# A change to a kernel

A Trainium2 kernel in Tile. Each change is traced through the code before it is run; then its result is given, and at the end why.

## The inputs

From the reference program:

~~~python
D_MODEL = 1024
BATCH = 1
SEQ = 512
DEPTH = 2
GRID_W = 64
CTX_LEN = 256
HEAD_DIM = 64
ROPE_THETA = 10000.0
Q_BLOCK = 128
RMS_EPS = 1e-6
H_A = 8
NOPE_A = 64
ROPE_A = 32
V_A = 64
Q_LORA = 384
KV_LORA = 256
H_B = 8
KV_B = 2
G_B = H_B // KV_B
AB_IN = Q_LORA + KV_LORA + ROPE_A + H_B * HEAD_DIM + 2 * KV_B * HEAD_DIM
AB_OUT = H_A * V_A + H_B * HEAD_DIM
H_C = 16
WIN_R = 8
WIN_C = 16
C_WIDTH = H_C * HEAD_DIM
N_GROUPS = 4
EXPERTS_PER_GROUP = 8
N_EXPERTS = N_GROUPS * EXPERTS_PER_GROUP
TOP_K = 2
D_EXPERT = 512
MOE_BLOCK = 128
N_EVEN = (DEPTH + 1) // 2
N_ODD = DEPTH // 2
RET_HEADS = 4
RET_HEAD_DIM = 128
RET_CHUNK = 128
DSA_HEADS = 8
DSA_HEAD_DIM = 64
DSA_PATTERNS = ((128, 1), (512, 4), (2048, 16))
DSA_BLOCK = 128
T5_BUCKETS = 32
T5_MAX_DIST = 2048
MLSTM_HEADS = 4
MLSTM_HEAD_DIM = 256
MLSTM_CHUNK = 128
MLSTM_CONV = 4
D_FF = 2816
FFN_CONV = 3
LN_EPS = 1e-5
DEEPNORM_ALPHA = (2.0 * DEPTH) ** 0.25
DEEPNORM_BETA = (8.0 * DEPTH) ** -0.25
N_ODD_2 = DEPTH // 2
def setup_inputs(seed=0):
    out = dict(first_inputs(seed))
    for name, value in second_inputs(seed + 1).items():
        if name != "x":
            out[name + "_2"] = value
    return out
def setup_inputs(seed=0):
    import zlib
    import numpy as np
    out = dict(_drawn_inputs(seed))
    spreads = {}
    factors = {'norm_mix': 2.919,
     'mla_q_norm': 5.634,
     'mla_kv_norm': 3.095,
     'gqa_q_norm': 6.619,
     'gqa_k_norm': 6.248,
     'na_rpb': 8.0,
     'moe_b_rg': 8.0,
     'moe_b_re': 4.073,
     'rel_bias_2': 6.45,
     'odd_conv_w_2': 5.348,
     'ffn_conv_b_2': 8.0}
    for name, (base, spread) in spreads.items():
        noise = np.random.default_rng([zlib.crc32(name.encode()), seed]).standard_normal(out[name].shape)
        drawn = base * np.exp(spread * noise) if base else spread * noise
        out[name] = __import__('jax').numpy.asarray(drawn.astype(out[name].dtype))
    for name, factor in factors.items():
        out[name] = (out[name] * factor).astype(out[name].dtype)
    return out
~~~

## The kernel

This version passes the check below. Parts that the changes do not touch are left out, as marked.

~~~python
import math
from contextlib import ExitStack, contextmanager
import numpy as np
import concourse.bass as bass
from concourse import mybir
F32 = mybir.dt.float32
F32R = mybir.dt.float32r
BF = mybir.dt.bfloat16
I32 = mybir.dt.int32
U32 = mybir.dt.uint32
AF = mybir.ActivationFunctionType
ALU = mybir.AluOpType
AX = mybir.AxisListType
PSUM = bass.MemoryType.PSUM
DRAM = bass.MemoryType.DRAM
P = 128
D = 1024
S = 512
CTX = 256
GW = 64
GR = 8
NE = 32
DE = 512
DFF = 2816
EPS = 1e-6
LNE = 1e-5
ALPHA = (2.0 * 2) ** 0.25
# ... lines 28 to 33 stand in the diff
    return ap.bitcast(F32)
class Pinned:
    def __init__(self, tc, eng):
        self.tc, self.eng = tc, eng
    def __getattr__(self, name):
        fn = getattr(self.eng, name)
        def call(*a, **k):
            return self.tc.keep_in_program_order(fn(*a, **k))
        return call
class InOrder:
    def __init__(self, tc, nc):
# ... lines 45 to 49 left out
class Ker:
    def __init__(self, tc, I, C, out, es):
        self.tc, self.nc, self.I, self.C, self.out = tc, tc.nc, I, C, out
# ... lines 53 to 57 left out
        self.dr = es.enter_context(self.pool(name="dr", bufs=1, space=DRAM))
        self.xp = es.enter_context(self.pool(name="xp", bufs=1))
        self.ident = self.const("ident", [P, P])
# ... lines 61 to 74 left out
    def banks(self):
        if not self.p8:
            self.p8 = self.es.enter_context(self.pool(name="p8", bufs=8, space=PSUM))
        return self.p8
    def pool(self, **k):
        if k.get("space") is not DRAM:
            k["reuse_waits"] = "tile"
        return self.tc.tile_pool(**k)
    def pad(self, es, n, side=None):
        self.npad = getattr(self, "npad", 0) + 1
        es.enter_context(self.pool(name=f"pad{self.npad}", bufs=1, side=side)).tile([P, n // 4], F32, name="pad")
    def const(self, name, shape, pool=None, dt=F32, tag=None):
        t = (pool or self.cp).tile(shape, dt, name=f"c_{name}", tag=tag or f"c_{name}", bufs=1)
        self.nc.scalar.dma_start(t, self.C[name])
        return t
    def rows(self, pool, ap, n, tag, bufs=None, eng=None):
# ... lines 91 to 111 left out
    def wchunk(self, src, pool=None, new=False, raw=None):
        if self.pre and not new:
            return self.pre.pop(0)
        if raw is None:
            raw = self.wraw(src)
        w = (pool or self.hlp).tile([P, 2] + list(src.shape[1:]), F32R, name="wh", tag="wh")
        hi, lo = w[:, 0], w[:, 1]
        keep = self.tc.keep_in_program_order if new else (lambda i: i)
        keep(self.nc.scalar.copy(hi, raw))
        keep((self.lo_eng or self.nc.vector).tensor_sub(lo, raw, f(hi)))
        return hi, lo
# ... lines 123 to 137 left out
    def dense_t(self, feat, tiles, w, evac, ps, pool, loads=None):
        ws = {}
        pre, n = self.hlp, self.nh + len(self.pre)
        with ExitStack() as es:
# ... lines 142 to 147 left out
            late = len(self.pre) == 4
            chunks(0)
            if not late:
                chunks(4)
            self.tiles_t(feat, tiles, ws, evac, ps, pool, loads, late and (lambda: chunks(4)))
    def tiles_t(self, feat, tiles, ws, evac, ps, pool, loads, more):
# ... lines 154 to 156 left out
        def half(t, c0):
            a = ps.tile([P, 512], F32, name="acc", tag="b")
            for k in range(8):
                hi, lo = ws[c0, k // 2 * 2]
                self.mm3(a, h[t][0][:, k, :], h[t][1][:, k, :], hi[:, k % 2, :], lo[:, k % 2, :], k == 0, k == 7)
            evac(t, c0, 512, a)
        tiles = list(tiles)
# ... lines 164 to 166 left out
        for grp in [tiles[:2]] + [[t] for t in tiles[2:]]:
# ... lines 168 to 171 left out
            if more:
                more()
                more = None
# ... lines 175 to 177 left out
    def warm(self, ps, src, n):
        a = ps.tile([P, 512], F32, name="warm", tag="b")
        for _ in range(n):
            self.tc.keep_in_program_order(self.nc.tensor.matmul(a, self.ident, src, start=True, stop=True))
    def split(self, hi, lo, src):
        self.nc.scalar.copy(hi, src)
        self.nc.vector.tensor_sub(lo, src, f(hi))
    def mm3(self, ps, ah, al, bh, bl, first, last):
        mm = self.nc.tensor.matmul
        mm(ps, ah, bh, start=first, stop=False)
        mm(ps, ah, bl, start=False, stop=False)
        mm(ps, al, bh, start=False, stop=last)
    def dense_s(self, hh, hl, tiles, w, K, groups, evac, ps, ck=2, lead=None, fill=()):
        KT = K // P
        fill = iter(fill)
        late = []
        def done(*a):
            late.append(evac(*a))
            while len(late) > 1:
                r = late.pop(0)
                if r:
                    r()
        for gi, grp in enumerate(groups):
            if not (lead and gi == 0):
                acc = {(c0, t): ps.tile([P, 512], F32, name="acc", tag="b") for (c0, n) in grp for t in tiles}
            def part(c0, n, t, k0, hi, lo):
                for k in range(hi.shape[1]):
                    kk = k0 + k
                    self.mm3(acc[c0, t][:, :n], hh[:, kk, t * P:(t + 1) * P], hl[:, kk, t * P:(t + 1) * P],
                             hi[:, k, :], lo[:, k, :], kk == 0, kk == KT - 1)
            def load(c0, n, k0, kn):
                return self.wchunk(w[k0 * P:(k0 + kn) * P, c0:c0 + n].rearrange("(k p) f -> p k f", p=P))
            if lead and gi == 0:
                ws = [(c0, n, k0, *load(c0, n, k0, min(ck, KT - k0))) for (c0, n) in grp for k0 in range(0, KT, ck)]
                acc = {}
                for t in tiles:
                    lead(t)
                    for (c0, n) in grp:
                        acc[c0, t] = ps.tile([P, 512], F32, name="acc", tag="b")
                        for (c1, n, k0, hi, lo) in ws:
                            if c1 == c0:
                                part(c0, n, t, k0, hi, lo)
                        done(t, c0, n, acc[c0, t][:, :n])
                continue
            for k0 in range(0, KT, ck):
                kn = min(ck, KT - k0)
                ws = []
                for (c0, n) in grp:
                    hi, lo = load(c0, n, k0, kn)
                    ws.append((c0, n, hi, lo))
                    if k0 + kn < KT:
                        for t in tiles:
                            part(c0, n, t, k0, hi, lo)
                        next(fill, lambda: None)()
                if k0 + kn == KT:
                    for t in tiles:
                        for (c0, n, hi, lo) in ws:
                            part(c0, n, t, k0, hi, lo)
                            done(t, c0, n, acc[c0, t][:, :n])
        if late[0]:
            late[0]()
    def dense_w(self, hh, hl, segs, w, K, cols, evac, ps, lead=0, part=None, step=None):
        KT = K // P
# ... lines 241 to 243 left out
        def prod(a, ws, at):
            for k in range(KT):
                self.mm3(a, ws[0][:, k, :], ws[1][:, k, :], at(hh[:, k]), at(hl[:, k]), k == 0, k == KT - 1)
# ... lines 247 to 260 left out
    def rstd(self, dst, src, inv_n, eps):
        nc = self.nc
        nc.scalar.activation(dst, src, AF.Sqrt, bias=self.eps[eps], scale=inv_n)
        nc.vector.reciprocal(dst, dst)
    def to_feat(self, src, hh, hl, t, ps, nk=8, k0=0, perm=None):
# ... lines 266 to 277 left out
        nc.scalar.activation(h if junk is None else junk, x, AF.Square, accum_out=ss)
# ... lines 279 to 293 left out
    def ada(self):
        nc = self.nc
        I = self.I
# ... lines 297 to 303 left out
    def ada_block(self, l, b, ap, ps, tag="b"):
        for p in self.ada_pieces(l, b, ap, ps, tag):
            p()
    def ada_pieces(self, l, b, ap, ps, tag, keep=None):
# ... lines 308 to 310 left out
        def tile(k):
            if k == 0:
                g["a"] = ps.tile([P, 512], F32, name="ad", tag=tag, bufs=3 if tag == "pt" else None)
                g["b"] = ap.tile([P, 512], F32, name="adab", tag="adab", bufs=1)
                nc.gpsimd.memset(g["b"], 0.0)
                for who in range(2):
                    nc.gpsimd.dma_start(self.quarters(g["b"], who), self.I["b_ada"][l, c0:c0 + 2048].rearrange("(j n) -> j n", j=4))
            for half in range(2):
                raw = self.wraw(self.I["w_ada"][l, k * P:(k + 1) * P, c0 + half * 1024:c0 + half * 1024 + 1024])
                for q in range(2):
                    j = half * 2 + q
                    nc.tensor.matmul(g["a"][j * 32:j * 32 + 32, :], self.ada_c[:, k, :], raw[:, q * 512:q * 512 + 512],
                                     start=k == 0, stop=k == 7)
            if k == 7:
                nc.vector.tensor_add(g["b"], g["b"], g["a"])
                if keep is not None:
                    keep.append(g["b"])
                    return
                for who in range(2):
                    nc.gpsimd.dma_start(self.mod[l, who, c0:c0 + 2048].rearrange("(j n) -> j n", j=4), self.quarters(g["b"], who))
# ... lines 331 to 333 left out
    def mod_rows(self, pool, l, who, i, tag, bufs=None, eng=None):
# ... lines 335 to 353 left out
    def spread2(self, pool, src, ps, tag, r0=0):
# ... lines 355 to 392 left out
    def attend(self, pool, pss, ps, groups, width, qw, fill=(), perm=None, pbufs=8, obufs=1, tbufs=3, ahead=1, sw=1024, sign=1.0):
        nc = self.nc
        fill = iter(fill)
# ... lines 396 to 435 left out
        for gi in range(len(groups) + ahead):
# ... lines 437 to 442 left out
            na, nb, i, j = len(a), len(b), 0, 0
# ... lines 444 to 467 left out
        self.nc.vector.tensor_reduce(nm, s, AX.X, ALU.max, negate=True)
    def mixer_ab(self, xO, begin=None):
        nc, tc, I = self.nc, self.tc, self.I
        NT = 6
        R = range(NT)
# ... lines 473 to 475 left out
        with ExitStack() as eo:
# ... lines 477 to 480 left out
            ea, ec = ExitStack(), ExitStack()
# ... lines 482 to 485 left out
            with ExitStack() as e3:
# ... lines 487 to 536 left out
                def evac(t, c0, n, acc):
                    dst = pA[:, t, c0:c0 + n] if c0 < 672 else pB[:, t, c0 - 672:c0 - 672 + n]
# ... lines 539 to 556 left out
                def latent(t):
                    for g0, gn in ((0, 3), (3, 2)):
# ... lines 559 to 561 left out
                        tmp = pc.tile([P, 3, P], F32, name="tmp", tag="tmp", bufs=2)
# ... lines 563 to 565 left out
                self.dense_s(hh, hl, R, I["ab_w_in"][0], D, [[(672, 384)], [(1056, 384)]], evac, ps,
                             fill=[lambda t=t: latent(t) for t in R])
# ... lines 568 to 602 left out
            with ExitStack() as e3:
# ... lines 604 to 687 left out
                early, late, ada = [], [], []
                tables = [self.rpb_tables(pp), self.dil_bias(pp, lambda: ps.tile([P, 512], F32, name="pt", tag="pt", bufs=3))]
                for t in R:
                    early += prep(t)
                    late += heads(t)
# ... lines 693 to 699 left out
                for i, p in enumerate(late):
                    steps[36 + i * 12 // len(late)].append(p)
# ... lines 702 to 707 left out
            sc = begin() if begin else None
            with ExitStack() as e1:
                pp = e1.enter_context(self.pool(name="abp", bufs=1))
                ps = e1.enter_context(self.pool(name="abps6", bufs=3, space=PSUM))
                self.pad(e1, 192, "right")
                self.weights(e1, 8, 0, "right")
                G = []
                def loads():
# ... lines 716 to 721 left out
                    if sc:
                        sc["loads"]()
                self.dense_t(lambda t, hh, hl: self.split(hh, hl, OT[:, :, t * P:(t + 1) * P]), R, I["ab_w_out"][0],
                             self.resid(pp, xO, lambda t: G[t >= 2], sc), ps, pp, loads)
        return sc
    def resid(self, pool, xO, G, sc=None):
        nc = self.nc
        def evac(t, c0, n, acc):
            tmp = pool.tile([P, 512], F32, name="rtmp", tag="rtmp", bufs=2)
            nc.vector.tensor_mul(tmp[:, :n], acc, G(t)[:, c0:c0 + n])
            nc.vector.tensor_add(xO[:, t, c0:c0 + n], xO[:, t, c0:c0 + n], tmp[:, :n])
            if sc and c0 + n == D:
                sc["tile"](t)
        return evac
    def scores(self, es, l, xO, t0, nt, who_of):
        nc, tc, I = self.nc, self.tc, self.I
        v = nc.vector
        T = nt * P
# ... lines 740 to 743 left out
        ps = es.enter_context(self.pool(name=f"mps{l}", bufs=3, space=PSUM))
        pl = es.enter_context(self.pool(name=f"mpl{l}", bufs=1, space=PSUM))
        hD = self.dr.tile([T, D], F32, name=f"hD{l}")
# ... lines 747 to 753 left out
        E = pk.tile([P, 2, nt, NE], BF, name="E")
        cb = pk.tile([P, nt, NE], BF, name="cb")
        r = pk.tile([P, 2, nt], F32, name="r")
        tri, one = (ph.tile([P, P], BF, name=n) for n in ("tri", "one"))
        gt = ph.tile([P, 4, nt], F32, name="gt")
        gx = ph.tile([P, nt, 4], F32, name="gx")
        Rm = ph.tile([P, 2, nt, P], BF, name="Rm")
        wp = pk.tile([P, 2, nt, 3], BF, name="wp")
        K = dict(E=E, cb=cb, r=r, wp=wp)
        C = {}
        def loads():
# ... lines 765 to 769 left out
            for w in who[::-1]:
                for i, x in enumerate(AB[w]):
                    nc.sync.dma_start(x, self.mod[l, w, (4 - i) * D:(5 - i) * D].partition_broadcast(P))
                v.scalar_tensor_tensor(AB[w][0], AB[w][0], 1.0, gn, ALU.add, ALU.mult)
            K["aid"] = self.const(f"aid{nt}", [P, 2, nt, 2], pk)
            C["desc"] = self.const("desc32", [P, NE], ph)
            C["iota"] = self.const("iota128", [P, P], ph)
            trf = self.const("tri", [P, P], ph)
            v.tensor_copy(tri, trf)
            nc.gpsimd.memset(one, 1.0)
        def tile(t):
            w = who_of(t)
            h = ph.tile([P, D], F32, name="mh", tag="mh", bufs=2)
            self.rms_mod_by(xO[:, t0 + t, :], AB[w][0], AB[w][1], h, hTs[t % 2].rearrange("p k t -> p (k t)"), 8)
            nc.scalar.dma_start(hD[t * P:(t + 1) * P, :], h)
            if t == nt - 1:
                self.warm(ps, xO[:, t0, 0:512], 5)
            hT = hTs[t % 2]
            for g in range(2):
                pt = ps.tile([P, 512], F32, name="pt", tag="b")
                for k in range(4):
                    nc.tensor.transpose(pt[:, k * P:(k + 1) * P], h[:, (g * 4 + k) * P:(g * 4 + k + 1) * P], self.ident)
                (nc.vector.tensor_copy if g else nc.scalar.copy)(
                    hT[:, g * 4:g * 4 + 4, :], pt.rearrange("p (k t) -> p k t", t=P))
            for k in range(8):
                nc.tensor.matmul(lgp[:, t, :], hT[:, k, :], wr[:, k, :], start=k == 0, stop=k == 7)
            if t == nt - 1:
                self.warm(ps, xO[:, t0, 0:512], 2)
            if t in ends:
                pick(ends[t], t + 1)
        ends = {nt - 3: 0, nt - 1: nt - 2}
        def pick(a, b):
# ... lines 802 to 804 left out
            def b3(ap, m):
                return ap.unsqueeze(2).broadcast_to([P, n, m])
            def row(ap, m):
                return ap.unsqueeze(1).broadcast_to([P, n, m])
# ... lines 809 to 812 left out
            v.reduce_max(gm, gl, axis=AX.X)
            def first_max(e, vals, mx, m):
# ... lines 815 to 817 left out
                v.reduce_max(x, e, axis=AX.X)
# ... lines 819 to 822 left out
            v.tensor_scalar(pen, og, -1.0, -NEG, ALU.add, ALU.mult)
            em = T3("em", NE)
            v.tensor_add(em.rearrange("p t (g e) -> p t g e", e=8), el.rearrange("p t (g e) -> p t g e", e=8),
                         pen.unsqueeze(3).broadcast_to([P, n, 4, 8]))
            v.reduce_max(m1, em, axis=AX.X)
            E0, E1 = E[:, 0, a:b], E[:, 1, a:b]
            first_max(E0, em, m1, NE)
            W = [self.marks(ph, E0, K["aid"][:, 0, a:b])]
            v.scalar_tensor_tensor(em, E0, 2 * NEG, em, ALU.mult, ALU.add)
            v.reduce_max(m2, em, axis=AX.X)
            first_max(E1, em, m2, NE)
            W.append(self.marks(ph, E1, K["aid"][:, 1, a:b]))
# ... lines 835 to 837 left out
            for t in range(a, b):
                for u in range(t):
                    nc.tensor.matmul(rv[:, t - a, :], one, cb[:, u, :], start=u == 0, stop=False)
                nc.tensor.matmul(rv[:, t - a, :], tri, cb[:, t, :], start=t == 0, stop=True)
            for k, e in enumerate((E0, E1)):
                tmp = T3("rtm", NE)
                v.tensor_mul(tmp, e, rv)
                v.reduce_sum(r[:, k, a:b], tmp, axis=AX.X)
                self.ranked(Rm[:, k, a:b], r[:, k, a:b], C["iota"])
                self.lists(sl, Rm[:, k, a:b], W[k], a == 0 and k == 0, b == nt and k == 1)
            v.tensor_sub(gx[:, a:b], gl, b3(gm, 4))
        def weights(wl):
# ... lines 850 to 853 left out
            keep(v.reduce_sum(gs, gx, axis=AX.X))
            keep(v.tensor_sub(m2, m2, m1))
            nc.scalar.activation(m2, m2, AF.Exp)
            v.scalar_tensor_tensor(gs, m2, 1.0, gs, ALU.add, ALU.mult)
# ... lines 858 to 860 left out
            for i in range(3):
                v.tensor_copy(wp[:, :, :, i], w)
                if i < 2:
                    v.tensor_sub(w, w, wp[:, :, :, i])
            sw = ps.tile([P, 512], F32, name="swp", tag="b")[:, :NE]
            for k in range(2):
                self.lists(sw, Rm[:, k], self.marks(ph, E[:, k], wp[:, k]), k == 0, k == 1)
                if k == 0:
                    self.warm(ps, xO[:, t0, 0:512], 1)
            v.tensor_copy(wl, sw)
        return dict(K=K, hD=hD, es=es, keep=keep, loads=loads, tile=tile, weights=weights, sl=sl)
    def marks(self, pool, sel, val):
        n, m, c = sel.shape[1], sel.shape[2], val.shape[2]
        W = pool.tile([P, n, c, m], BF, name="Wm", tag=f"Wm{n}{c}{m}", bufs=2 if n * c < 12 or m < NE else 1)
        (self.nc.vector if c > 2 else self.nc.gpsimd).tensor_tensor(W, sel.unsqueeze(2).broadcast_to([P, n, c, m]),
                                     val.unsqueeze(3).broadcast_to([P, n, c, m]), ALU.mult)
        return W
    def ranked(self, R, r, iota):
        n = r.shape[1]
        self.nc.vector.tensor_tensor(R, iota.unsqueeze(1).broadcast_to([P, n, P]), r.unsqueeze(2).broadcast_to([P, n, P]),
                                     ALU.is_equal)
    def lists(self, acc, R, W, first, last):
        n, c = W.shape[1], W.shape[2]
        for t in range(n):
            for i in range(c):
                self.nc.tensor.matmul(acc, R[:, t, :], W[:, t, i, :], start=first and t + i == 0,
                                      stop=last and (t, i) == (n - 1, c - 1))
    def places(self, acc, tix):
        self.nc.vector.tensor_scalar(tix, acc, BIG, None, ALU.add)
        self.nc.vector.tensor_scalar(tix, tix, 1, None, ALU.arith_shift_right)
    def both(self, dst, src, ps, off=None, ctx=None):
        n = src.shape[1]
        d = ps.tile([P, 512], F32, name="bth", tag="b")[:, :2 * n].rearrange("p (h n) -> p h n", h=2)
        for h in range(2):
            for r in (0, 64):
                self.nc.tensor.matmul(d[r:r + 64, h], self.ident[:, h * 64:h * 64 + 64], src, start=True, stop=True)
        if off is None:
            self.nc.vector.tensor_copy(dst, d)
        else:
            self.nc.vector.tensor_scalar(dst, d, 2.0, off, ALU.mult, ALU.add)
            if ctx is not None:
                self.nc.vector.tensor_scalar(ctx, d, 2.0 * CTX - BIG, None, ALU.is_lt)
    def moe(self, l, xO, t0, nt, who_of, sc=None, then=()):
        nc, tc, I = self.nc, self.tc, self.I
        T = nt * P
        if sc is None:
            sc = self.scores(ExitStack(), l, xO, t0, nt, who_of)
            sc["loads"]()
            for t in range(nt):
                sc["tile"](t)
        hD = sc["hD"]
        Y = self.dr.tile([2 * T, D], F32, name=f"Y{l}")
        tix = self.cp.tile([P, NE + NOB], I32, name="tix", tag="tix")
        eid = self.cp.tile([P, NOB + 1], I32, name="eid", tag="eid")
        with ExitStack() as e1:
            self.ahead(e1, MRING, first=8 if l else 0)
            pw = e1.enter_context(self.pool(name=f"mw{l}", bufs=1))
            wl = pw.tile([P, 2, NE + NOB], F32, name="wl")
            idx = pw.tile([P, 2, NE + NOB], I32, name="idx")
# ... lines 920 to 925 stand in the diff
                self.places(sc["sl"], tix[:, :NE])
                nc.vector.tensor_copy(slf, sc["sl"])
                sc["weights"](wlf)
# ... lines 929 to 935 stand in the diff
            ws = sorted({who_of(t) for t in range(nt)}, reverse=True)
            src = self.rows_of(pg, [self.mod[l, w, 5 * D:6 * D] for w in ws] + ([I["norm_final"]] if l else []), "gsrc")
            def gains():
                if l:
# ... lines 940 to 946 stand in the diff
                self.gain = self.spread2(px, src, ps, "gain", 0 if l else 8)
                if l == 0:
                    self.dgain = self.spread2(px, src, ps, "dgain")
                    nc.vector.tensor_sub(self.dgain, self.dgain, self.gain)
            xo = xg[NE % 3]
            slots = idx[:, :, NE:NE + 1], (wl[:, :, NE:NE + 1], None if l else ctx[:, :, NE:NE + 1]), Y, T, px, ps
            def overflow():
                nov = nc.values_load(eid[0:1, NOB:NOB + 1], min_val=0, max_val=NOB)
                ev = nc.sync.value_load(eid[0:1, 0:1], min_val=0, max_val=NE - 1)
                self.n = RING - 1
                with tc.If(nov > 0):
                    w = self.ex_load_w(l, ev)
# ... lines 959 to 965 stand in the diff
            gains()
            self.n = RING + 11
            with tc.If(nov > 1):
                with tc.For_i(1, nov, 1):
                    for a, w0 in ((tix, NE), (idx[:, 0], NE), (idx[:, 1], NE), (eid, 0), (wl[:, 0], NE), (wl[:, 1], NE),
                                  *([] if l else [(ctx[:, 0], NE), (ctx[:, 1], NE)])):
                        sh = px.tile([P, NOB - 1], a.dtype, name="sh", tag="sh")
                        nc.vector.tensor_copy(sh, a[:, w0 + 1:w0 + NOB])
                        nc.vector.tensor_copy(a[:, w0:w0 + NOB - 1], sh)
                    self.ex_load(tix[:, NE:NE + 1], xo, hD, T)
                    ev = nc.sync.value_load(eid[0:1, 0:1], min_val=0, max_val=NE - 1)
                    self.ex_block(self.ex_load_w(l, ev), xo, slots, px, ps)
        def finish(es, ps):
            es.enter_context(e3)
            py = es.enter_context(self.pool(name=f"my{l}", bufs=4, side="right"))
            y = {}
            if l:
                self.spare = lambda: pg.tile([P, D], F32, name="xg2", tag="xg2")
            def load(t):
                y[t] = py.tile([P, 2, D], F32, name="yp", tag="yp")
                self.nc.sync.dma_start(y[t], Y[2 * t * P:2 * (t + 1) * P, :].rearrange("(p k) d -> p k d", k=2))
            def add(t):
                a, x = y[t][:, 0, :], xO[:, t0 + t, :]
                self.nc.vector.tensor_add(a, a, y[t][:, 1, :])
                self.nc.vector.tensor_add(x, x, a)
# ... lines 991 to 1004 stand in the diff
            cn = ps.tile([P, 512], F32, name="cnp", tag="b")
# ... lines 1006 to 1012 stand in the diff
            v.tensor_scalar(nb, nb, -1.0, 0.0, ALU.add, ALU.max)
            nbw = T2("nbw", P, BF, NE)
            v.tensor_copy(nbw, nb.broadcast_to([NE, P]))
            tri2 = T2("tri2", 2 * NE, BF, NE)
            v.tensor_copy(tri2[:, 0:NE], tri[:NE, :NE])
            v.tensor_add(tri2[:, NE:], tri[:NE, :NE], self.ident[:NE, :NE])
            t_["nbw"], t_["tri2"] = nbw, tri2
        def blocks():
            asc = t_["iota"][:, :NOB]
            oc = ps.tile([P, 512], F32, name="ocp", tag="b")
            nc.tensor.matmul(oc[:, :2 * NE], t_["nbw"], t_["tri2"], start=True, stop=True)
            ov = T2("ov", 2 * NE)
            v.tensor_copy(ov, oc[:, :2 * NE])
            ge = px.tile([P, NOB, NE], F32, name="ge", tag="ge", bufs=1)
            v.tensor_tensor(ge, ov[:, NE:].unsqueeze(1).broadcast_to([P, NOB, NE]),
                            asc.unsqueeze(2).broadcast_to([P, NOB, NE]), ALU.is_le)
            ef = T2("ef", NOB)
# ... lines 1030 to 1042 stand in the diff
                v.tensor_copy(bl, ii)
                v.scalar_tensor_tensor(rm, bl, float(-P), hi, ALU.mult, ALU.add)
                v.tensor_scalar(neg, hi, 0.0, -1000.0, ALU.is_lt, ALU.mult)
                v.tensor_add(bl, bl, og)
                v.tensor_add(bl, bl, neg)
                W2 = px.tile([P, nt, NOB], F32, name="W2", tag="W2", bufs=1)
                v.tensor_tensor(W2, asc.unsqueeze(1).broadcast_to([P, nt, NOB]), bl.unsqueeze(2).broadcast_to([P, nt, NOB]),
                                ALU.is_equal)
                R2 = px.tile([P, nt, P], BF, name="R2", tag=f"R2{k}", bufs=1)
                self.ranked(R2, rm, t_["iota"])
                t_[k] = R2, [self.marks(px, W2, val[:, k]) for val in (K["aid"], K["wp"])]
        def fill():
            so, sw = (ps.tile([P, 512], F32, name=n, tag="b")[:, :NOB] for n in ("sop", "swp"))
            for k in range(2):
                for acc, W in zip((so, sw), t_[k][1]):
                    self.lists(acc, t_[k][0], W, k == 0, k == 1)
            self.places(so, tix[:, NE:])
            for dst, acc, o in ((idx, so, off), (wl, sw, None)):
# ... lines 1061 to 1067 stand in the diff
    def ex_w(self, name, l, e):
        w = self.I[name]
        return w[l, e] if isinstance(e, int) else w[l, bass.ds(e, 1)].rearrange("o a b -> (o a) b")
    def ex_load_w(self, l, e):
        gu = [self.ex_w(n, l, e).rearrange("(p k) f -> p k f", p=P) for n in ("moe_w_gate", "moe_w_up")]
        d = self.ex_w("moe_w_down", l, e)
        gu = [[self.wraw(w[:, k:k + 2, :]) for w in gu] for k in (0, 2, 4, 6)]
# ... lines 1075 to 1082 stand in the diff
                c = (g * 4 + k) * P
                self.tc.keep_in_program_order(self.nc.tensor.transpose(pt[:, k * P:(k + 1) * P], xg[:, c:c + P], self.ident))
            (self.nc.vector.tensor_copy if g else self.nc.scalar.copy)(x[:, g * 4:g * 4 + 4, :], pt.rearrange("p (k t) -> p k t", t=P))
        return x
    def ex_in(self, a, w, x, h, ks):
        for k in ks:
            for j in range(2):
                self.mmo(a[j * 64:j * 64 + 64, :], x[:, k, h * 64:h * 64 + 64], w[0][k // 2][j][:, k % 2, :], start=k == 0, stop=k == 7)
    def ex_act(self, a, px):
        sg = px.tile([P, DE], F32, name="sg", tag="sg")
        for c in (slice(0, 256), slice(256, 512)):
            self.nc.scalar.activation(sg[64:, c], a[:64, c], AF.Silu)
            self.nc.vector.tensor_mul(sg[64:, c], sg[64:, c], a[64:, c])
        return sg
    def ex_out(self, w, sg, h, idx, wl, Y, T, px, ps):
        nc = self.nc
        pt = ps.tile([P, 512], F32, name="pt", tag="b")
        at = px.tile([P, 4, 64], F32, name="aT", tag="aT")
        for k in range(4):
            self.tc.keep_in_program_order(
                nc.tensor.transpose(pt[:, k * 64:k * 64 + 64], sg[64:, k * P:(k + 1) * P], self.ident[64:, 64:]))
        nc.vector.tensor_copy(at, pt[:, :256].rearrange("p (k t) -> p k t", k=4))
        acc = ps.tile([P, 512], F32, name="ea", tag="b")
        for k in range(4):
            for c in range(2):
                self.mmo(acc[c * 64:c * 64 + 64, :], at[:, k, :], w[1][k][:, c * 512:c * 512 + 512], start=k == 0, stop=k == 3)
        y = px.tile([P, 512], F32, name="ey", tag="ey")
        wl, ctx = wl
        gain = self.gain
        if ctx is not None:
            gain = y
            self.tc.keep_in_program_order(
                nc.vector.scalar_tensor_tensor(y, self.dgain, ctx[:, h], self.gain, ALU.mult, ALU.add))
        nc.vector.scalar_tensor_tensor(y, acc, wl[:, h], gain, ALU.mult, ALU.mult)
        nc.gpsimd.indirect_dma_start(Y.rearrange("t (h d) -> (t h) d", h=2), bass.IndirectOffsetOnAxis(ap=idx[:, h], axis=0), y, None,
                                     bounds_check=4 * T - 1, oob_is_err=False)
    def ex_rest(self, w, x, sg, out, px, ps):
        a = ps.tile([P, 512], F32, name="ea", tag="b")
        self.ex_in(a, w, x, 1, range(8))
# ... lines 1122 to 1136 stand in the diff
                w1 = self.ex_load_w(l, e + 1)
            else:
                over = overflow()
            self.ex_in(a, w, x, 0, range(2, 5))
            if e + 1 < NE:
                x1 = self.ex_x(xg[(e + 1) % 3], px, ps)
            self.ex_in(a, w, x, 0, range(5, 8))
            sg = self.ex_act(a, px)
# ... lines 1145 to 1159 stand in the diff
    def ex_arms(self, more, w, x, sg, out, px, ps):
        if more is None:
            return self.ex_rest(w, x, sg, out, px, ps)
        with self.tc.If(more < out[3]) as many:
            self.ex_rest(w, x, sg, out, px, ps)
        with many.Else():
            self.ex_out(w, sg, 0, *out)
    def rpb_tables(self, pool):
        nc = self.nc
        self.U = U = self.dr.tile([2, 8, 16, 504], F32, name="U")
        rp = pool.tile([P, 8, 31], F32, name="rp")
        for r in range(8):
            nc.sync.dma_start(rp[r * 16:(r + 1) * 16], self.I["na_rpb"][0, :, 7 - r:15 - r, :])
        def write():
            for m, (a, b) in enumerate(((-8, 8), (-15, 16))):
                u = pool.tile([P, 63, 8], F32, name="u", tag="u", bufs=2)
                nc.gpsimd.memset(u, -NEG)
                nc.vector.tensor_scalar(u[:, a + 31:b + 31, :], rp[:, :, a + 15:b + 15].rearrange("p r c -> p c r"), -1.0, None, ALU.mult)
                nc.gpsimd.dma_start(U[m].rearrange("r h j -> (r h) j"), u.rearrange("p c r -> p (c r)"))
# ... lines 1179 to 1188 left out
    def mixer_na(self, xO, begin=None, finish=None):
        nc, tc, I = self.nc, self.tc, self.I
# ... lines 1191 to 1199 left out
        with ExitStack() as e1:
            ph = e1.enter_context(self.pool(name="nah", bufs=1))
            OB = ph.tile([P, 4, 512], F32, name="naO")
            OA = xO[:, 0:2, :].rearrange("p a (b n) -> p (a b) n", n=512)
            with ExitStack() as e2:
# ... lines 1205 to 1208 left out
                flip = self.const("flipc", [P, P], pp)
                vs, bank = {}, [None]
                def values(g, tiles):
                    kw = {}
                    def one(t):
# ... lines 1214 to 1218 left out
                        for k in range(8):
                            hi, lo = kw["w"][k // 4]
                            self.mm3(a[:, :256], hh[:, k, t * P:(t + 1) * P], hl[:, k, t * P:(t + 1) * P],
                                     hi[:, k % 4, :], lo[:, k % 4, :], k == 0, k == 7)
                        (self.nc.scalar.copy if t % 2 else self.nc.vector.tensor_copy)(vs[g][:, t, :], a[:, :256])
                    return [lambda t=t: one(t) for t in tiles]
                with ExitStack() as e3:
                    ps = e3.enter_context(self.pool(name="naps", bufs=8, space=PSUM))
                    nA, parts, sel = self.nmod
                    load, add = finish(e3, ps) if finish else (None, None)
                    pn = e3.enter_context(self.pool(name="nan", bufs=1, side="right"))
                    with self.pinned():
                        self.table(AF.Sqrt)
                        for t in range(4 if add else 0):
# ... lines 1233 to 1243 left out
                        def scale(t):
                            self.nc.vector.reciprocal(ss[t], ss[t])
                            self.nc.vector.scalar_tensor_tensor(hs[t], xO[:, t, :], ss[t], A[1 if t < 2 else 0], ALU.mult, ALU.mult)
                        def turn(t, g):
# ... lines 1248 to 1250 left out
                            for k in range(g, g + 4):
                                o = pt[:, (k - g) * P:(k - g + 1) * P]
                                self.nc.tensor.matmul(o, parts, sel[:, 16 * w + k:16 * w + k + 1].broadcast_to([96, P]), start=True, stop=False)
                                self.nc.tensor.matmul(o, hs[t][:, k * P:(k + 1) * P], self.ident, start=False, stop=True)
# ... lines 1255 to 1257 left out
                        for t in range(NT + 2):
                            if add and t < NT:
                                junk[t] = add(t)
                                if 0 < t < 3:
                                    load(t + 3)
                            if add and t == 0:
# ... lines 1264 to 1279 left out
                pss = e2.enter_context(self.pool(name="nas", bufs=2, space=PSUM))
                ps = e2.enter_context(self.pool(name="naps3", bufs=1, space=PSUM))
# ... lines 1282 to 1313 left out
                def table(hg):
# ... lines 1315 to 1317 left out
                    def gl(m, c0, c1, kw, n, dst):
                        u = U[m, 0, hg, 0:1]
                        src = bass.AP(u.tensor, u.offset + (16 + kw + c0) * 8, [[8, c1 - c0], [16 * 504, 8], [1, n]])
                        nc.scalar.dma_start(t[c0 * 8:c1 * 8, dst:dst + n], src)
# ... lines 1322 to 1327 left out
                def group(hg, half):
                    e, i = hg // 2, hg % 2
                    main = 64 * i
                    def unit(qt):
# ... lines 1332 to 1334 left out
                        def score(s, nm):
# ... lines 1336 to 1338 left out
                            for dst, c0, n in ((b, 0, 256), (b + 256, 256 + kl[0] * P, nl)):
                                for j, q in enumerate((h, l)):
                                    nc.tensor.matmul(s[:, dst:dst + n], q[:, qt * P:(qt + 1) * P], k[:, c0:c0 + n],
                                                     start=j == 0, stop=j == 1)
                            mc = self.sm.tile([P, 1], F32, name="mc")
                            nc.vector.tensor_reduce(mc, s[:, b:b + 256], AX.X, ALU.min)
# ... lines 1345 to 1351 left out
                    def col(k):
                        def at(u):
                            kl = KEYS[half * 2 + u]
                            return 256 + kl.index(k) * P if k in kl else 512
                        return at
                    def val(t):
                        return lambda: vs[hg // 4][:, t, (hg % 4) * 64:(hg % 4) * 64 + 64]
                    return dict(units=[unit(half * 2), unit(half * 2 + 1)], main=main, out=out, n=640,
                                keys=[(lambda u, k=k: k * P, val(k)) for k in range(2)] +
                                     [(col(k), val(2 + k)) for k in range(half, half + 3)])
                for p in project(0):
                    p()
                fill = []
                for e in range(8):
# ... lines 1366 to 1369 left out
                    fill += ps_ + [None] * (8 - len(ps_))
                self.attend(pg, pss, ps, [group(hg, half) for hg in range(16) for half in range(2)], 640, 256, fill,
                            perm=flip, ahead=2, sign=-1.0)
            sc = begin() if begin else None
            with ExitStack() as e2:
# ... lines 1375 to 1377 left out
                ps = e2.enter_context(self.pool(name="naps4", bufs=3, space=PSUM))
                G = []
                def loads():
                    G.append(self.mod_rows(po, 1, 0, 2, "gl", eng=nc.sync))
                    if sc:
                        sc["loads"]()
# ... lines 1384 to 1386 left out
                self.dense_t(feat2, range(4), I["na_w_out"][0], self.resid(po, xO[:, 2:6, :], lambda t: G[0], sc), ps, po, loads)
        return sc
    def final_norm(self, es, xO, hh, hl, ps, finish):
        nc, tc = self.nc, self.tc
        xD = self.dr.tile([S, D], F32, name="xD")
        load, add = finish(es, ps)
# ... lines 1393 to 1399 left out
        def scale(t):
# ... lines 1401 to 1403 left out
            dst = xD.rearrange("(r c) d -> c r d", c=GW)[t * 16:(t + 1) * 16]
# ... lines 1405 to 1464 left out
    def even_mixer(self, xO, normed=False, finish=None):
        nc, tc, I = self.nc, self.tc, self.I
        w = I["even_w_in_2"][0]
        Bd = self.Bd
        with ExitStack() as e1:
            OT = xO[:, 4:6, :].rearrange("p a (b n) -> p (a b) n", n=512)
            with ExitStack() as e2:
# ... lines 1472 to 1479 left out
                with ExitStack() as e3:
# ... lines 1481 to 1487 left out
                    def evr(t, c0, n, a):
                        av = a.rearrange("p (h d) -> p h d", d=P)
                        r = ph.tile([P, 4, P], F32, name="rr", tag="rr", bufs=2)
                        tm = ph.tile([P, 4, 64], F32, name="rm", tag="rm", bufs=2)
# ... lines 1492 to 1498 left out
                        tm = ph.tile([P, 4, 64], F32, name="rm", tag="rm", bufs=2)
                        nc.vector.tensor_mul(tm, x2, cb)
                        nc.vector.tensor_add(r[:, :, 64:128], r[:, :, 64:128], tm)
                        def flip():
# ... lines 1503 to 1505 left out
                            dst = qr if c0 == 0 else kr
# ... lines 1507 to 1565 left out
                with ExitStack() as e3:
# ... lines 1567 to 1618 left out
                    fill = [[] for _ in range(32)]
# ... lines 1620 to 1652 left out
    def conv_ffn(self, l, xO, dst=None):
        nc, tc, I = self.nc, self.tc, self.I
# ... lines 1655 to 1703 left out
    def odd_mixer(self, xO):
        nc, tc, I = self.nc, self.tc, self.I
        w = I["odd_w_in_2"][0]
        v_ = nc.vector
        with ExitStack() as e1:
# ... lines 1709 to 1711 left out
            with ExitStack() as e2:
# ... lines 1713 to 1802 left out
                with ExitStack() as e3:
# ... lines 1804 to 1807 left out
                    for h in range(4):
                        a = ps.tile([P, 512], F32, name="nb", tag="b")
                        nc.tensor.matmul(a, selh[:, h, :], nM, start=True, stop=True)
                        nb = pt_.tile([P, 512], F32, name="nbs", tag="nbs")
                        nc.scalar.copy(nb, a)
                        pT = pt_.tile([P, 4, 512], F32, name="pmT", tag="pmT")
                        for jt in range(4):
                            n = 512 - jt * P
                            E = pt_.tile([P, 512], F32, name="E", tag="E", bufs=3)
# ... lines 1817 to 1841 left out
    def program(self, stop):
# ... lines 1843 to 1848 left out
        def fin(finish, nt):
            with ExitStack() as es:
                load, add = finish(es, es.enter_context(self.pool(name="tfs", bufs=8, space=PSUM)))
# ... lines 1852 to 1905 left out
        sc = self.mixer_ab(xO, lambda: self.scores(ExitStack(), *to0))
# ... lines 1907 to 1911 left out
        sc = self.mixer_na(xO, lambda: self.scores(ExitStack(), *to1), finish)
# ... lines 1913 to 1917 left out
def consts():
# ... lines 1919 to 1921 left out
    tok = np.arange(S)
# ... lines 1923 to 1931 left out
    for nt in (4, 6):
# ... lines 1933 to 1936 left out
    c["iota128"] = np.tile(np.arange(P, dtype=f4), (P, 1))
# ... lines 1938 to 1950 left out
    mult = (n <= 128) * 1.0 + (n % 4 == 0) + (n % 16 == 0)
# ... lines 1952 to 1968 left out
def build(tc, I, C, out, stop=None):
    with ExitStack() as es:
        K = Ker(tc, I, C, out, es)
        K.program(stop)
def kernel(**inputs):
# ... lines 1974 to 1977 left out
    arrays, I, C = {}, {}, {}
    for group, dst, src in (("in", I, layout(inputs)), ("const", C, consts())):
        for name, a in src.items():
            key = f"{group}_{name}_dram"
            arrays[key] = a
            dst[name] = nc.dram_tensor(key, a.shape, mybir.dt.from_np(a.dtype), kind="ExternalInput").ap()
# ... lines 1984 to 1988 left out
~~~

## The check

Each version is built for the chip and then run in the instruction-level simulator with its race detector on. The run must end, and the outputs must be finite and agree with the reference within bounds. A version can fail by a data race, a semaphore race, a deadlock, NaN or inf, wrong values, a read of memory that it has not written, or a refusal by the build. The simulator fills memory that was never written with NaN and refuses most reads of bytes that still belong to an earlier tile. Tile gives a tile its slot at its first write; tiles of one tag take their slots in the order in which the code first writes them, while other ready work may be reordered; a deadlock over slots is found when the kernel is built.

## Change 1, to the kernel above

~~~diff
--- before.py
+++ after.py
@@ -28,6 +28,7 @@
 BIG = 65536.0
 NEG = -1.0e30
 NOB = 12
+TWO = 3
 RING = 4
 MRING = 28
 def f(ap):
@@ -920,6 +921,8 @@
             slf, wlf = (pw.tile([P, NE], F32, name=n) for n in ("slf", "wlf"))
             off = pw.tile([P, 1], F32, name="off")
             ctx = None if l else pw.tile([P, 2, NE + NOB], F32, name="ctx")
+            two = dict(tix=pw.tile([P, NE], I32, name="tix2"), idx=pw.tile([P, 2, NE], I32, name="idx2"),
+                       wl=pw.tile([P, 2, NE], F32, name="wl2"), ctx=None if l else pw.tile([P, 2, NE], F32, name="ctx2"))
             for h in range(2):
                 nc.gpsimd.memset(off[h * 64:h * 64 + 64], 2 * BIG + h)
             with sc["es"]:
@@ -929,7 +932,7 @@
             e3 = sc["keep"]
             pg = e3.enter_context(self.pool(name=f"mg{l}", bufs=1, side="right"))
             px = e1.enter_context(self.pool(name=f"mx{l}", bufs=2, side="right"))
-            ps = e1.enter_context(self.pool(name=f"mqs{l}", bufs=8, space=PSUM))
+            ps = e1.enter_context(self.pool(name=f"mqs{l}", bufs=6, space=PSUM))
             xg = [pg.tile([P, D], F32, name=f"xg{i}", tag=f"xg{i}") for i in range(3)]
             for g in xg:
                 nc.gpsimd.memset(g, 0.0)
@@ -940,7 +943,7 @@
                     self.gfin = self.spread(pg, src, 8, ps, "xg1")
                 else:
                     self.nA = {w: self.spread(pg, self.nmod[0], 16 * w + 8, ps, f"xg{i}") for i, w in enumerate(ws)}
-            past = self.past(nt, sc["K"], idx, tix, wl, eid, px, ps, off, ctx)
+            past = self.past(nt, sc["K"], idx, tix, wl, eid, px, ps, off, ctx, two)
             def first():
                 self.both(idx[:, :, :NE], slf, ps, off, None if l else ctx[:, :, :NE])
                 self.both(wl[:, :, :NE], wlf, ps)
@@ -959,7 +962,7 @@
                 self.n = -1
                 self.raws = [self.wraw(s) for s in then]
                 return nov, w
-            nov, w = self.experts(l, tix, idx, wl, ctx, xg, hD, Y, T, px, ps,
+            nov, w = self.experts(l, tix, idx, wl, ctx, two, xg, hD, Y, T, px, ps,
                                   [first] + past + ([] if l else [self.shift_scale]), overflow)
             with tc.If(nov > 0):
                 self.ex_block(w, xo, slots, px, ps, nc.values_load(tix[64:65, NE:NE + 1], min_val=0, max_val=int(BIG)))
@@ -991,14 +994,28 @@
                 return y[t][:, 1, :]
             return load, add
         return finish
-    def past(self, nt, K, idx, tix, wl, eid, px, ps, off, ctx):
+    def past(self, nt, K, idx, tix, wl, eid, px, ps, off, ctx, two):
         nc = self.nc
         v = nc.vector
         def T2(name, n, dt=F32, p=P):
             return px.tile([p, n], dt, name=name, tag=name, bufs=1)
         t_ = {}
+        def second():
+            t_["iota"], t_["tri"] = self.const("iota128", [P, P], px), self.const("tri", [P, P], px)
+            so, sw = (ps.tile([P, 512], F32, name=n, tag="b")[:, :NE] for n in ("so2", "sw2"))
+            for k in range(2):
+                rm = T2(f"rm{k}", nt)
+                v.tensor_scalar(rm, K["r"][:, k], float(-P), None, ALU.add)
+                R2 = px.tile([P, nt, P], BF, name="R2", tag=f"R2{k}", bufs=1)
+                self.ranked(R2, rm, t_["iota"])
+                for acc, val in ((so, K["aid"]), (sw, K["wp"])):
+                    self.lists(acc, R2, self.marks(px, K["E"][:, k], val[:, k]), k == 0, k == 1)
+            self.places(so, two["tix"])
+            for dst, acc, o in ((two["idx"], so, off), (two["wl"], sw, None)):
+                t = T2("ovs2", NE)
+                v.tensor_copy(t, acc)
+                self.both(dst, t, ps, o, two["ctx"] if o is not None else None)
         def count():
-            t_["iota"], t_["tri"] = self.const("iota128", [P, P], px), self.const("tri", [P, P], px)
             tri = t_["tri"]
             one = T2("one", 1, BF)
             v.memset(one, 1.0)
@@ -1006,7 +1023,9 @@
             for t in range(nt):
                 nc.tensor.matmul(cn[:NE, 0:1], K["cb"][:, t, :], one, start=t == 0, stop=t == nt - 1)
             nb, nbi = T2("nb", 1, F32, NE), T2("nbi", 1, I32, NE)
-            v.tensor_scalar(nb, cn[:NE, 0:1], float(P - 1), None, ALU.add)
+            v.reduce_sum(nb, self.ident[:NE, TWO:NE], axis=AX.X)
+            v.scalar_tensor_tensor(nb, nb, float(-P), cn[:NE, 0:1], ALU.mult, ALU.add)
+            v.tensor_scalar(nb, nb, float(P - 1), None, ALU.add)
             v.tensor_copy(nbi, nb)
             v.tensor_scalar(nbi, nbi, 7, None, ALU.arith_shift_right)
             v.tensor_copy(nb, nbi)
@@ -1030,13 +1049,19 @@
             v.reduce_sum(ef, ge, axis=AX.X)
             v.tensor_scalar(eid[:, :NOB], ef, float(NE - 1), None, ALU.min)
             v.tensor_copy(eid[:, NOB:NOB + 1], ov[:, 2 * NE - 1:2 * NE])
+            late = T2("late", NE)
+            v.tensor_scalar(late, t_["iota"][:, :NE], float(TWO), None, ALU.is_ge)
             for k in range(2):
+                tmp = px.tile([P, nt, NE], F32, name="ptmp", tag="ptmp", bufs=1)
+                hi, bl, rm, neg = (T2(f"{n}{k}", nt) for n in ("hi", "bl", "rm", "ng"))
+                v.tensor_mul(tmp, K["E"][:, k], late.unsqueeze(1).broadcast_to([P, nt, NE]))
+                v.reduce_sum(hi, tmp, axis=AX.X)
+                v.tensor_scalar(hi, hi, 1.0, float(-P), ALU.add, ALU.mult)
+                v.tensor_add(hi, hi, K["r"][:, k])
                 tmp = px.tile([P, nt, NE], F32, name="ptmp", tag="ptmp", bufs=1)
                 v.tensor_mul(tmp, K["E"][:, k], ov[:, :NE].unsqueeze(1).broadcast_to([P, nt, NE]))
                 og = T2(f"os{k}", nt)
                 v.reduce_sum(og, tmp, axis=AX.X)
-                hi, bl, rm, neg = (T2(f"{n}{k}", nt) for n in ("hi", "bl", "rm", "ng"))
-                v.tensor_scalar(hi, K["r"][:, k], float(-P), None, ALU.add)
                 ii = T2(f"ii{k}", nt, I32)
                 v.tensor_copy(ii, hi)
                 v.tensor_scalar(ii, ii, 7, None, ALU.arith_shift_right)
@@ -1061,7 +1086,7 @@
                 t = T2("ovs", NOB)
                 v.tensor_copy(t, acc)
                 self.both(dst[:, :, NE:], t, ps, o, ctx[:, :, NE:] if ctx is not None and o is not None else None)
-        return [count, blocks, fill]
+        return [second, count, blocks, fill]
     def ex_load(self, tix, xg, hD, T):
         self.nc.gpsimd.indirect_dma_start(xg, None, hD, bass.IndirectOffsetOnAxis(ap=tix, axis=0),
                                           bounds_check=T - 1, oob_is_err=False)
@@ -1075,8 +1100,9 @@
         return gu, [self.wraw(d[k * P:(k + 1) * P, :]) for k in range(4)]
     def mmo(self, *a, **k):
         self.tc.keep_in_program_order(self.nc.tensor.matmul(*a, **k))
-    def ex_x(self, xg, px, ps):
-        x = px.tile([P, 8, P], F32, name="xT", tag="xT")
+    def ex_x(self, xg, px, ps, x=None):
+        if x is None:
+            x = px.tile([P, 8, P], F32, name="xT", tag="xT")
         for g in range(2):
             pt = ps.tile([P, 512], F32, name="pt", tag="b")
             for k in range(4):
@@ -1122,15 +1148,19 @@
         sg2 = self.ex_act(a, px)
         self.ex_out(w, sg, 0, *out)
         self.ex_out(w, sg2, 1, *out)
-    def experts(self, l, tix, idx, wl, ctx, xg, hD, Y, T, px, ps, past, overflow):
+    def experts(self, l, tix, idx, wl, ctx, two, xg, hD, Y, T, px, ps, past, overflow):
         nc = self.nc
         for e in range(2):
             self.ex_load(tix[:, e:e + 1], xg[e % 3], hD, T)
         x = self.ex_x(xg[0], px, ps)
         w = self.ex_load_w(l, 0)
-        a = ps.tile([P, 512], F32, name="ea", tag="b")
+        a = ps.tile([P, 512], F32, name="ea", tag="ea", bufs=2)
         self.ex_in(a, w, x, 0, range(2))
         for e in range(NE):
+            more = nc.values_load(tix[64:65, e:e + 1], min_val=0, max_val=int(BIG))
+            if e >= TWO:
+                tok = two["tix"][:, e:e + 1]
+                more2 = nc.values_load(tok[0:1], min_val=0, max_val=int(BIG))
             if e + 2 <= NE:
                 self.ex_load(tix[:, e + 2:e + 3], xg[(e + 2) % 3], hD, T)
             if e + 1 < NE:
@@ -1145,15 +1175,22 @@
             if e < len(past):
                 past[e]()
             if e + 1 < NE:
-                a = ps.tile([P, 512], F32, name="ea", tag="b")
+                a = ps.tile([P, 512], F32, name="ea", tag="ea", bufs=2)
                 self.ex_in(a, w1, x1, 0, range(2))
             out = idx[:, :, e:e + 1], (wl[:, :, e:e + 1], None if l else ctx[:, :, e:e + 1]), Y, T, px, ps
-            more = nc.values_load(tix[64:65, e:e + 1], min_val=0, max_val=int(BIG))
+            def second():
+                with self.tc.If(more2 < T):
+                    self.ex_load(tok, xg[e % 3], hD, T)
+                    at = [q if q is None else q[:, :, e:e + 1] for q in (two["idx"], two["wl"], two["ctx"])]
+                    self.ex_block(w, xg[e % 3], (at[0], at[1:], Y, T, px, ps), px, ps,
+                                  nc.values_load(tok[64:65], min_val=0, max_val=int(BIG)), x)
             self.ex_arms(more, w, x, sg, out, px, ps)
+            if e >= TWO:
+                second()
             w, x = w1, x1
         return over
-    def ex_block(self, w, xg, out, px, ps, more=None):
-        x = self.ex_x(xg, px, ps)
+    def ex_block(self, w, xg, out, px, ps, more=None, x=None):
+        x = self.ex_x(xg, px, ps, x)
         a = ps.tile([P, 512], F32, name="ea", tag="b")
         self.ex_in(a, w, x, 0, range(8))
         self.ex_arms(more, w, x, self.ex_act(a, px), out, px, ps)
~~~

### Trace

1. Hunks in order.
- `TWO = 3`: a new constant.
- `two`: four new tiles in `pw` (`tix2`, `idx2`, `wl2`, `ctx2`).
- `mqs{l}`: default `bufs` goes from 8 to 6 (PSUM, tag "b").
- `past` and `experts` receive `two`.
- `second` in `past`: loads `iota`/`tri`, uses PSUM tiles `so2`, `sw2` (tag "b") and tags `rm{k}`, `R2{k}`, `ovs2`, and writes `two`.
- `count`: `nb` is lowered by 128 for experts ≥ 3.
- `blocks`: `late`, an extra `ptmp` tile, `hi` = r − 128 or r − 256.
- `past` returns four pieces.
- `ex_x` and `ex_block` accept an existing `x`.
- `experts`: `a` moves to tag "ea" with `bufs=2`; `more` is loaded at the loop head; `more2`, `tok`; a new `If(more2 < T)` block for e ≥ 3.

2. PSUM space. Tag "b" takes 6 banks and tag "ea" takes 2, which gives 8, as before. `ex_rest` and `ex_block` name a tile "ea" but tag it "b". `first`, `both` and `ex_out` use "b". `spread` and `spread2` are left out. The total stays at 8 banks of 2 KiB.

3. Do six "b" slots suffice? In `second`, `so` and `sw` are live together. `so` is released after `v.tensor_copy(t, acc)`, and then `both` takes one more tile: three at most. `ex_block` inside the new If takes `pt`, `pt`, `a`, then in `ex_rest` `a`, `pt`, `acc`, `pt`, `acc`. Each is read soon after its write, with no reader behind a later allocation. Tag "ea": `a` of e is last read by `ex_act` before `a` of e+1 is first written, so two slots never block. No "b" tile stays live across the Ifs, since the pending `a` now sits on "ea". No slot cycle arises here.

4. Who writes `two` before the first read? The list is `[first, second, count, blocks, fill]`, plus `shift_scale` for l = 0. `past[e]()` runs `first` at e=0, `second` at e=1, `count` at e=2, `blocks` at e=3, `fill` at e=4. The first read, `nc.values_load(tok[0:1], ...)`, is at the head of e=3, two trips after `self.places(so, two["tix"])`. `idx2`, `wl2` and `ctx2` are written whole by `both` at e=1. `t_["iota"]` and `t_["tri"]` are set at e=1, before `count` and `blocks` use them. `overflow()` runs at e=31, after `fill` at e=4. The moved `more` reads `tix[64:65, e]`, which `self.places(sc["sl"], tix[:, :NE])` writes before the loop. Every read has its writer.

5. Accumulation in `second`. `so` and `sw` are separate tiles, so separate banks. `lists` gives `start=True` only at k=0, t=0, i=0 for each. The Trainium skill, "PSUM — Partial Sum Buffer", says a start clears the written-bits of its own bank only, so the interleaved groups do not disturb each other.

6. SBUF tags. `marks` in `px` with m=32 builds `Wm{nt}2{32}` and `Wm{nt}3{32}`, new tags, each read by `lists` before the next k writes. `rm0`, `rm1`, `R20`, `R21` are shared with `blocks` at `bufs=1`; their readers in `second` finish at e=1, and `blocks` writes at e=3. `rm` keeps the shape [P, nt]. The two `ptmp` tiles per k are written, reduced, then replaced, in order. Growth at nt=6: `Wm` 6·2·32·2 = 768 B (bufs 1, as n·c=12) and 1152 B; `pw` 128+256+256+256 = 896 B; `late` and `ovs2` 128 B each. About 3 KiB; the total cannot be formed because the ring sizes are left out.

7. Counting. `reduce_sum(nb, ident[:32, 3:32])` gives 1 for partitions ≥ 3 and 0 otherwise. `scalar_tensor_tensor` has one PSUM input, `cn`, and both inputs start at partition 0, which is legal for VectorE. Expert 5 with count 300: 300−128+127 = 299, >>7 = 2, −1 = 1 overflow block for ranks 256..299. Count 200: 199>>7 = 1, −1 = 0, all handled by the second block. Count 50: 49>>7 = 0, clamped to 0. Count 0: −1>>7 = −1, clamped by `max`. Expert 1 with count 200: 327>>7 = 2, one block, as before. In `blocks`, `hi` = (late+1)·(−128) + r: rank 256 of expert 5 gives 0, rank 130 gives −126 and `neg` pushes it away; rank 130 of expert 1 gives 2. Both counts agree.

8. Experts 0..2 in `two`. `second` also lists their ranks 128..255, but `if e >= TWO` never reads those columns, so no row of `Y` is written twice. An empty slot gives BIG>>1 = 32768, which is above T, so `more2 < T` is false and the index is skipped by `bounds_check`.

9. Is `xg[e % 3]` free at the end of trip e? At e=3, `xg[0]` held expert 3, transposed into `x` during e=2. Trip 3 prefetches into `xg[2]` (expert 5) and reads `xg[1]`. Trip 4 later loads expert 6 into `xg[0]`, after the If in program order; both accesses are to one tracked tile. At e=30 the load of `tix[:, 32:33]` goes to `xg[32 % 3]` = `xg[2]` = `xo`. The second block at e=30 uses `xg[0]` and at e=31 `xg[1]`, so `xo` survives. Unfilled rows hold earlier finite data or the memset zeros.

10. Why pass `x`? Tag "xT" has two slots, held by `x` and `x1`. A third tile inside the If would need one of them while `x1` is still unread; `self.ex_x(xg, px, ps, x)` overwrites `x` instead, after `ex_arms` has finished reading it. At e=31 `x1` is not renewed, and `x` is expert 31's tile, which has no later reader. Tag "sg" has two slots: the outer `sg` is last read in `ex_arms`, before the If, which needs `sg` and `sg2` together. That fits.

11. Weights. `w` (12 `wraw` chunks) is now read once more in the If, while `w1` (12 more) is loaded: 24, and `MRING` alone is 28. At e=31 `overflow` loads another 12 under `If(nov > 0)` while `w` is live, the same 24 as `ex_arms` already demanded after it. `wraw` is left out.

12. Control flow. The closure `second` is called in its own trip, so `tok`, `more2`, `w`, `x` are current. `ex_arms` inside it nests `If(more < out[3])` in an If; the passing `with tc.If(nov > 0): self.ex_block(..., values_load(...))` has this shape, and `out[3]` is `T` in the new tuple. `at[1:]` unpacks as `wl, ctx`, with `ctx` None for l=1. `more` and `more2` live for one trip each.

13. Weighing. No fault follows from the printed lines. The riskiest access is the overwrite of `x` and `xg[e % 3]` inside the If, closed by `ex_arms` preceding it and by `xo = xg[NE % 3]` being slot 2. Remaining risks are SBUF space, registers and slot handling across Ifs at build time. The forecast is a pass.

Verdict before the run: it passes the check (chance of passing: 70 in 100).

### Result

The version passed the check. It also gave the right result on a Trainium2 chip.

## Why change 1 passed

A near version deadlocked:

~~~text
DeadlockException: Deadlock detected!
Tile sg_6780 (needed by I-6733, BassTileConditionalBlock from kernel.py::1180) is waiting for a slot of tag 'sg' (without tag= or offset=, a tile's tag is its name) of pool 'mx0' (bufs=2); only 1 of that tag's slots is held (by sg_6558), but this control-flow block can't start until as many are free as its body uses.
If the tiles on a line above must be live at the same time, raise bufs= for their tag or give some of them another tag.
  line 2020, in kernel: with _tile.TileContext(nc) as tc:
~~~

From that version to this one:

~~~diff
--- before.py
+++ after.py
@@ -1158,4 +1158,8 @@
         self.ex_in(a, w, x, 0, range(2))
         for e in range(NE):
+            more = nc.values_load(tix[64:65, e:e + 1], min_val=0, max_val=int(BIG))
+            if e >= TWO:
+                tok = two["tix"][:, e:e + 1]
+                more2 = nc.values_load(tok[0:1], min_val=0, max_val=int(BIG))
             if e + 2 <= NE:
                 self.ex_load(tix[:, e + 2:e + 3], xg[(e + 2) % 3], hD, T)
@@ -1175,13 +1179,13 @@
                 self.ex_in(a, w1, x1, 0, range(2))
             out = idx[:, :, e:e + 1], (wl[:, :, e:e + 1], None if l else ctx[:, :, e:e + 1]), Y, T, px, ps
-            more = nc.values_load(tix[64:65, e:e + 1], min_val=0, max_val=int(BIG))
             def second():
-                tok = two["tix"][:, e:e + 1]
-                with self.tc.If(nc.values_load(tok[0:1], min_val=0, max_val=int(BIG)) < T):
+                with self.tc.If(more2 < T):
                     self.ex_load(tok, xg[e % 3], hD, T)
                     at = [q if q is None else q[:, :, e:e + 1] for q in (two["idx"], two["wl"], two["ctx"])]
                     self.ex_block(w, xg[e % 3], (at[0], at[1:], Y, T, px, ps), px, ps,
                                   nc.values_load(tok[64:65], min_val=0, max_val=int(BIG)), x)
-            self.ex_arms(more, w, x, sg, out, px, ps, second if e >= TWO else None)
+            self.ex_arms(more, w, x, sg, out, px, ps)
+            if e >= TWO:
+                second()
             w, x = w1, x1
         return over
@@ -1191,11 +1195,9 @@
         self.ex_in(a, w, x, 0, range(8))
         self.ex_arms(more, w, x, self.ex_act(a, px), out, px, ps)
-    def ex_arms(self, more, w, x, sg, out, px, ps, then=None):
+    def ex_arms(self, more, w, x, sg, out, px, ps):
         if more is None:
             return self.ex_rest(w, x, sg, out, px, ps)
         with self.tc.If(more < out[3]) as many:
             self.ex_rest(w, x, sg, out, px, ps)
-            if then:
-                then()
         with many.Else():
             self.ex_out(w, sg, 0, *out)
~~~

The tightest place is tag "sg" in `mx0`, which has two slots. The new block under `If(more2 < T)` runs `ex_block`, which takes one `sg` in `self.ex_act(a, px)` and then `sg2` in `ex_rest`, both live: two slots. The outer `sg` must therefore be released first. It is, because `self.ex_arms(more, w, x, sg, out, px, ps)` finishes both arms before `if e >= TWO: second()`.

The near version called `then()` inside `If(more < out[3])`. There the outer `sg` is still held, since both arms of that If read it in `ex_out`, so one slot was free while the block nested in it needed two. By the line numbers of the diff, the blocked kernel.py::1180 is the near version's `with self.tc.If(nc.values_load(tok[0:1], min_val=0, max_val=int(BIG)) < T):`. The message says this: one slot held by sg_6558, sg_6780 waiting, bufs=2. sg_6558 is likely the outer `sg`, and sg_6780 is one made inside that nested block; the message gives a source line for the block, not for the tiles. In the earlier kernel `If(more < out[3])` used, beside the outer `sg`, only `sg2`, one more slot, which fit.

The same rule is likely why `x` is passed into `ex_x` and `a` has its own tag "ea"; no run without them is shown.

The trace in hindsight. Step 10 decided it: "the outer `sg` is last read in `ex_arms`, before the If, which needs `sg` and `sg2` together", the very point the near version broke. Step 6 is false in "each read by `lists` before the next k writes": `Wm{nt}2{32}` at nt=4 has n·c = 8 < 12, so bufs=2 and k=1 need not wait; harmless. Step 10 is also wrong that `x1` is "still unread" when the If starts: `self.ex_in(a, w1, x1, 0, range(2))` has read part of it by then; its later readers keep the slot held. Steps 2 (`spread`, `spread2`), 6 (SBUF total) and 11 (`wraw`, the ring) rested on left-out lines. The pass settles SBUF space, registers and slot handling across the Ifs; the chip run confirms the values for these inputs.

To carry over. When a change adds or nests an If block, count per tag the tiles its body uses (at most `bufs`), add the other tiles of that tag still held when it starts, and compare with `bufs`.
